# A change to a kernel

A Trainium2 kernel in raw Bass for eight cores. Each change is traced through the code before it is run; then its result is given, and at the end why.

## The inputs

From the reference program:

~~~python
D_MODEL = 2048
BATCH = 1
SEQ = 256
DEPTH = 1
D_MIX = D_MODEL
D_CONV = D_MIX // 2
CONV_GROUPS = 16
CONV_WIDTH = 3
D_MLSTM = D_MIX - D_CONV
MLSTM_HEADS = 4
MLSTM_HEAD_DIM = D_MLSTM // MLSTM_HEADS
MLSTM_CHUNK = 64
N_KEYS = 128
N_EXPERTS = N_KEYS * N_KEYS
PEER_HEADS = 8
PEER_TOPK = 16
D_KEY = 256
PEER_BLOCK = 128
EPS = 1e-6
D_IN_PROJ = 3 * D_CONV + 4 * D_MLSTM + 2 * MLSTM_HEADS
kernel_name = "hymba_conv_mlstm_peer_layer"
_drawn_inputs = setup_inputs
def setup_inputs(seed: int = 0) -> dict:
    key = jax.random.key(seed)
    ks = jax.random.split(key, 16)
    f32 = jnp.float32
    nrm = lambda k, shape, s: jax.random.normal(k, shape, f32) * s
    x = jax.random.normal(ks[0], (BATCH, SEQ, D_MODEL), f32)
    norm_mix_g = 1.0 + nrm(ks[1], (DEPTH, D_MODEL), 0.02)
    w_in = nrm(ks[2], (DEPTH, D_MODEL, D_IN_PROJ), D_MODEL ** -0.5)
    b_igate = nrm(ks[3], (DEPTH, MLSTM_HEADS), 0.1)
    b_fgate = jnp.linspace(3.0, 6.0, MLSTM_HEADS, dtype=f32)[None, :] + nrm(ks[4], (DEPTH, MLSTM_HEADS), 0.1)
    conv_w = nrm(ks[5], (DEPTH, CONV_WIDTH, D_CONV), CONV_WIDTH ** -0.5)
    mlstm_norm_g = 1.0 + nrm(ks[6], (DEPTH, D_MLSTM), 0.02)
    w_out = nrm(ks[7], (DEPTH, D_MIX, D_MODEL), D_MIX ** -0.5)
    norm_ffn_g = 1.0 + nrm(ks[8], (DEPTH, D_MODEL), 0.02)
    w_query = nrm(ks[9], (DEPTH, D_MODEL, PEER_HEADS * D_KEY), D_MODEL ** -0.5)
    sub_keys_1 = nrm(ks[10], (DEPTH, N_KEYS, D_KEY // 2), (D_KEY // 2) ** -0.5)
    sub_keys_2 = nrm(ks[11], (DEPTH, N_KEYS, D_KEY // 2), (D_KEY // 2) ** -0.5)
    expert_u = nrm(ks[12], (DEPTH, N_EXPERTS, D_MODEL), D_MODEL ** -0.5)
    expert_v = nrm(ks[13], (DEPTH, N_EXPERTS, D_MODEL), PEER_HEADS ** -0.5)
    norm_final_g = 1.0 + nrm(ks[14], (D_MODEL,), 0.02)
    return {"x": x, "norm_mix_g": norm_mix_g, "w_in": w_in, "b_igate": b_igate,
            "b_fgate": b_fgate, "conv_w": conv_w, "mlstm_norm_g": mlstm_norm_g,
            "w_out": w_out, "norm_ffn_g": norm_ffn_g, "w_query": w_query,
            "sub_keys_1": sub_keys_1, "sub_keys_2": sub_keys_2, "expert_u": expert_u,
            "expert_v": expert_v, "norm_final_g": norm_final_g}
def setup_inputs(seed=0):
    import zlib
    import numpy as np
    out = dict(_drawn_inputs(seed))
    spreads = {}
    factors = {'b_igate': 200.0, 'mlstm_norm_g': 11.384, 'norm_final_g': 21.516, 'norm_ffn_g': 11.915}
    for name, (base, spread) in spreads.items():
        noise = np.random.default_rng([zlib.crc32(name.encode()), seed]).standard_normal(out[name].shape)
        drawn = base * np.exp(spread * noise) if base else spread * noise
        out[name] = __import__('jax').numpy.asarray(drawn.astype(out[name].dtype))
    for name, factor in factors.items():
        out[name] = (out[name] * factor).astype(out[name].dtype)
    return out
~~~

## The kernel

This version passes the check below. Parts that the changes do not touch are left out, as marked.

~~~python
from contextlib import ExitStack
import concourse.bass as bass
from concourse import mybir
ALU = mybir.AluOpType
ACT = mybir.ActivationFunctionType
AX_X = mybir.AxisListType.X
F32 = mybir.dt.float32
U32 = mybir.dt.uint32
P = 128
CORES = 8
EPS = 1e-6
LOWEST = -3.4028234663852886e38
FAR = 1e30
EXP_FLOOR = -200.0
T, D = 256, 2048
OWN = T // CORES
C = D // P
UC = C // 2
NH, DH = 4, 256
DC, DM = 1024, 1024
NK, DK = 128, 128
PH, TOPK = 8, 16
HALF = TOPK // 2
BLOCK = D // 4
UW = 2048
MATRICES = (("q", 8), ("k", 8), ("cx", 8), ("cc", 8), ("v", 8), ("cb", 8), ("o", 8), ("out", 16),
            ("query0", 8), ("query1", 8))
FIRST = {}
WEIGHT_TILES = 0
for _name, _n in MATRICES:
    FIRST[_name] = WEIGHT_TILES
    WEIGHT_TILES += _n
SLOTS = 16
SHARES = 4
NAMED_BANKS = ((4, 7, 6, 4), (4, 5, 6, 7))
SPREAD_BANKS = (5, 7)
SMALL = {}
SMALL_W = 0
# ... lines 39 to 42 left out
def hybrid_layer(nc, x, small, gains, weights, expert_u, expert_v, out):
    with ExitStack() as ctx:
        def sb(name, shape, dt=F32):
            return ctx.enter_context(nc.sbuf_tensor(name, shape, dt))
        def sem(name):
            return ctx.enter_context(nc.semaphore(name))
# ... lines 49 to 53 left out
        G = work[:, 0:D]
        GT = work[:, D:2 * D].rearrange("p (k m) -> p k m", m=P)
# ... lines 56 to 61 left out
        place = sb("place", [P, T])
        part = lambda name: smalls[:, SMALL[name]]
        same_token, iota16 = part("same_token"), place[:, 0:TOPK]
# ... lines 65 to 68 left out
        rows = sb("rows", [P, 7, T])
        Z, E, LF, F_SUM, A, ONES, VALID = (rows[:, i, :] for i in range(7))
        SEEN_BIAS = rows[:, 3, :]
# ... lines 72 to 75 left out
        mixT = sb("mixT", [P, C, OWN])
        x1, xn2, u_nat = G[:, 0:BLOCK], G[:, BLOCK:2 * BLOCK], G[:, 3 * BLOCK:4 * BLOCK]
        xn2T = G[:, 2 * BLOCK:3 * BLOCK].rearrange("p (c m) -> p c m", m=P)
# ... lines 79 to 85 left out
        X_SQ, X_MS, X_ROOT, X_INV, X_TMP = (col(2 * i, 2) for i in range(5))
        M_MAX, F_OWN, M_T, LIMIT, NQ, DEN = (col(10 + i) for i in range(6))
        SQ, MS, ROOT, INV, TMP, WARM, EPS_COL, TOKEN_AHEAD = (col(16 + i) for i in range(8))
        area = x_nat[:, :, :].rearrange("p a d -> p (a d)")
        taken = [0]
        def after_window(words):
            taken[0] += words
            assert taken[0] <= 2 * D
            return area[:, taken[0] - words:taken[0]]
        pairs = lambda n: after_window(2 * n).rearrange("p (s n) -> p s n", s=2)
# ... lines 96 to 100 left out
        match = after_window(2 * TOPK * TOPK).rearrange("p (s k a) -> p s k a", s=2, a=TOPK)
        idx_f = pairs(TOPK)
        gate, dots, acts = pairs(TOPK), pairs(TOPK), pairs(TOPK)
        total = after_window(2)
        spread = after_window(2 * TOPK * OWN).rearrange("p (g k t) -> p g k t", g=2, t=OWN)
        idx, v_idx = sb("idx", [P, 2, TOPK], U32), sb("v_idx", [P, 2, TOPK], U32)
        unused = after_window(TOPK)
        own_spot, count = after_window(TOPK), after_window(TOPK * OWN)
        used = after_window(TOPK)
        nonzero = match.rearrange("p s k a -> p (s k a)").rearrange("p (k t) -> p k t", t=OWN)
        per_share = lambda: after_window(SHARES * TOPK).rearrange("p (r k) -> p r k", k=TOPK)
        four = lambda n: after_window(n * SHARES).rearrange("p (i r) -> p i r", r=SHARES)
        spot_i, spot_f, key, top_key = after_window(TOPK).bitcast(U32), after_window(TOPK), after_window(TOPK), after_window(HALF)
        share_key, share_i, share_acts, share = four(1), four(3).bitcast(U32), per_share(), four(1)
        alone, share_f, same_key = ([after_window(TOPK) for _ in range(3)], [four(3) for _ in range(3)],
                                    [per_share() for _ in range(3)])
        turned = sxT[:, :, :].rearrange("p k m -> p (k m)")
        named = (turned, work[:, D - TOPK:2 * D - TOPK])
        own_names, named_or_own = work[:, 2 * D - TOPK:2 * D], work[:, D - TOPK:2 * D]
        to_column = [t.rearrange("p (r n) -> p r n", r=SHARES) for t in (turned, work[:, D:2 * D], turned)]
        to_row = [rows[:, 2 * i:2 * i + 2, :].rearrange("p a t -> p (a t)").rearrange("p (r m) -> p r m", m=P)
                  for i in range(3)]
        products = [xnT[:, i * UC:(i + 1) * UC, :].rearrange("p k t -> p (k t)") for i in range(2)]
        ps = ctx.enter_context(nc.psum_tensor("ps", [P, 8, 512], F32))
        flat = ps[:, :, :].rearrange("p b n -> p (b n)")
# ... lines 126 to 157 left out
        s_done, s_copied, soft_in, soft_out, idx_ready, acts_ready, v_idx_ready, spread_ready = (
            sem("s_done"), sem("s_copied"), sem("soft_in"), sem("soft_out"), sem("idx_ready"), sem("acts_ready"),
            sem("v_idx_ready"), sem("spread_ready"))
        idx_named, names_copied, shares_found, routes_ready, shares_ready, main_ready, mixed = (
            sem("idx_named"), sem("names_copied"), sem("shares_found"), sem("routes_ready"), sem("shares_ready"),
            sem("main_ready"), sem("mixed"))
        spots_known = sem("spots_known")
        y_sum_done, y_root_done, out_ready = (
            sem("y_sum_done"), sem("y_root_done"), sem("out_ready"))
        def slot(n):
            return n % SLOTS
        def wait_landed(eng, n):
            if n < WEIGHT_TILES:
                eng.wait_ge(landed[slot(n)], 16 * (n // SLOTS + 1))
            else:
                eng.wait_ge(gathered[slot(n)], 16 * ((n - WEIGHT_TILES) // SLOTS + 1))
        def u_tile(g, k):
            return WEIGHT_TILES + TOPK * g + k
        def v_tile(g, k):
            return u_tile(g, k) + 2 * TOPK
        def last_of(name):
            return FIRST[name] + dict(MATRICES)[name]
        def free_slot(eng, n):
            before = n - SLOTS
            if before < 0:
                return
            if before < WEIGHT_TILES:
                eng.wait_ge(tile_used, before + 1)
                return
            m = before - WEIGHT_TILES
            if m < 2 * TOPK:
                eng.wait_ge(dotted, m + 1)
            else:
                eng.wait_ge(summed, m - 2 * TOPK + 1)
        with nc.Block() as block:
            @block.sync
            def _(sp):
                for a in range(2):
                    sp.dma_start(x_nat[:, a, :], x[a * P:(a + 1) * P, :]).then_inc(x_landed[a], 16)
                for n in range(WEIGHT_TILES):
                    free_slot(sp, n)
                    sp.dma_start(ring[:, slot(n), :], weights[n]).then_inc(landed[slot(n)], 16)
                sp.wait_ge(out_ready, 1)
                sp.dma_start(out[:, 0:T], x1[:, 0:T]).then_inc(out_stored, 16)
                sp.wait_ge(out_stored, 16)
                sp.wait_ge(rest_stored, 16)
            @block.gpsimd
            def _(pool):
                pool.memset(ident, 0.0).then_inc(constants, 1)
                pool.iota(place[:, :], [[1, T]], base=0, channel_multiplier=0,
                          allow_small_or_imprecise_dtypes=True).then_inc(constants, 1)
                pool.wait_ge(constants, 2)
                pool.affine_select(out=ident, in_=ident, compare_op=ALU.not_equal, fill=1.0, base=0,
                                   pattern=[[-1, P]], channel_multiplier=1).then_inc(constants, 1)
                pool.wait_ge(small_landed, 16)
                for g in range(2):
                    src = part("gate_w").rearrange("p (k n) -> p k n", k=C)[:, :, g * NH:(g + 1) * NH]
                    nc.gpsimd.tensor_copy(gate_w[:, g, :, :].rearrange("p k (h t) -> p k h t", h=NH),
                                          src.unsqueeze(3).broadcast_to([P, C, NH, OWN])).then_inc(gate_w_ready, 1)
                pool.wait_ge(sx_done, 4)
                pool.iota(own_spot, [[P, TOPK]], base=P, channel_multiplier=1,
                          allow_small_or_imprecise_dtypes=True).then_inc(spots_known, 1)
                pool.iota(count, [[1, TOPK * OWN]], base=0, channel_multiplier=0,
                          allow_small_or_imprecise_dtypes=True).then_inc(spots_known, 1)
                def routes(i):
                    pool.wait_ge(shares_found, i + 1)
                    pool.wait_ge(spots_known, 2)
                    for r in range(SHARES):
                        last = nc.gpsimd.tensor_scalar(to_row[i][:, r, :], place[:, 0:P], share_f[i][:, 1, r:r + 1], None, ALU.is_equal)
                    last.then_inc(routes_ready, 1)
                    for r in range(SHARES):
                        last = nc.gpsimd.tensor_scalar(to_column[i][:, r, :], count, share_f[i][:, 2, r:r + 1], None, ALU.is_equal)
                    last.then_inc(routes_ready, 1)
                for g in range(2):
                    for k in range(TOPK):
                        if g == 1 and k == HALF:
                            routes(1)
                        if k % HALF == 0:
                            pool.wait_ge(idx_ready, 2 * g + k // HALF + 1)
                        n = u_tile(g, k)
                        free_slot(pool, n)
                        pool.indirect_dma_start(
                            ring[:, slot(n), :], None, expert_u,
                            bass.IndirectOffsetOnAxis(ap=idx[:, g, k:k + 1], axis=0))\
                            .then_inc(gathered[slot(n)], 16)
                    if g == 1:
                        pool.wait_ge(mixed, 1)
                    routes(2 * g)
                for g in range(2):
                    pool.wait_ge(v_idx_ready, g + 1)
                    for k in range(TOPK):
                        n = v_tile(g, k)
                        free_slot(pool, n)
                        pool.indirect_dma_start(
                            ring[:, slot(n), :], None, expert_v,
                            bass.IndirectOffsetOnAxis(ap=v_idx[:, g, k:k + 1], axis=0),
                            bounds_check=NK * NK - 1, oob_is_err=False).then_inc(gathered[slot(n)], 16)
            @block.tensor
            def _(pe):
                def weight_tile(n):
                    wait_landed(pe, n)
                    return ring[:, slot(n), :]
                def project(name, lhs, groups, bank, after=None):
                    rows_of, width = P // groups, 1024 // groups
                    for i in range(8):
                        w = weight_tile(FIRST[name] + i)
                        for kk in range(2):
                            k = 2 * i + kk
                            for g in range(groups):
                                last = nc.tensor.matmul(
                                    ps[g * rows_of:(g + 1) * rows_of, bank, 0:width], lhs(k, g),
                                    w[:, kk * 1024 + g * width:kk * 1024 + (g + 1) * width],
                                    start=k == 0, stop=k == C - 1)
                        last.then_inc(tile_used, 1)
                        if after is not None and i in after:
                            after[i]()
                own = lambda k, g: xnT[:, k, T - OWN:T]
                own_and_before = lambda k, g: xnT[:, k, T - 64:T]
                pe.wait_ge(constants, 3)
# ... lines 277 to 307 left out
                def turn_G(j):
                    pe.wait_ge(G_copied, j + 1)
                    if j >= 2:
                        pe.wait_ge(GT_ready, j - 1)
                    for c in range(4):
                        last = nc.tensor.transpose(ps[:, 2 + j % 2, c * P:(c + 1) * P],
                                                   G[:, j * BLOCK + c * P:j * BLOCK + (c + 1) * P], ident)
                    last.then_inc(G_turned, 1)
# ... lines 316 to 374 left out
                for bank in (5, 7):
                    nc.tensor.matmul(ps[:, bank, 0:1], same_token, SQ, start=True, stop=True).then_inc(sum_done, 1)
                pe.wait_ge(xn2_ready, 1)
                for c in range(4):
# ... lines 379 to 383 left out
                last.then_inc(rep_done, 1)
                def name_quarter(g, i):
                    pe.wait_ge(idx_ready, 2 * g + i // 2 + 1)
                    bank = NAMED_BANKS[g][i]
                    for k in range(4):
                        last = nc.tensor.matmul(ps[:, bank, k * P:(k + 1) * P],
                                                idx_f[:, g, 4 * i + k:4 * i + k + 1].broadcast_to([P, P]), ident,
                                                start=True, stop=True)
                    last.then_inc(idx_named, 1)
                def name_first_half():
                    pe.wait_ge(s_copied, 1)
                    name_quarter(0, 0)
                    name_quarter(0, 1)
                def name_second_half():
                    name_quarter(0, 2)
                    pe.wait_ge(names_copied, 1)
                    name_quarter(0, 3)
                pe.wait_ge(xn2T_ready, 1)
                for g in range(2):
                    project(f"query{g}", lambda k, h: xn2T[:, k % 4, k // 4 * OWN:(k // 4 + 1) * OWN], NH, 4 + g,
                            after=({}, {4: name_first_half, 5: name_second_half})[g])
                    pe.wait_ge(q_copied, g + 2)
                    for c in range(2):
                        last = nc.tensor.transpose(ps[:, 4 + g, T + c * P:T + (c + 1) * P],
# ... lines 408 to 411 left out
                        last = nc.tensor.matmul(ps[:, 7 - g, s * NK:(s + 1) * NK], qT[:, s, :], keys[:, s, :],
                                                start=True, stop=True)
                    last.then_inc(s_done, 1)
                pe.wait_ge(names_copied, 4)
                pe.wait_ge(s_copied, 2)
                for i in range(4):
                    name_quarter(1, i)
                pe.wait_ge(names_copied, 5)
                nc.tensor.matmul(ps[:, 4, :], ident, x1, start=True, stop=False, skip_group_check=True)
                def main_part(g, start, stop):
                    pe.wait_ge(main_ready, g + 1)
                    return nc.tensor.matmul(ps[:, SPREAD_BANKS[g], :], ident,
                                            spread[:, g, :, :].rearrange("p k t -> p (k t)"), start=start, stop=stop,
                                            skip_group_check=True)
                def shared_part(i, start, stop):
                    pe.wait_ge(shares_ready, i + 1)
                    for r in range(SHARES):
                        last = nc.tensor.matmul(ps[:, SPREAD_BANKS[(i + 1) // 2], :], to_row[i][:, r, :], to_column[i][:, r, :],
                                                start=start and r == 0, stop=stop and r == SHARES - 1,
                                                skip_group_check=True)
                    return last
                pe.wait_ge(names_copied, 8)
                main_part(0, True, False)
                shared_part(0, False, True).then_inc(mixed, 1)
                shared_part(1, True, False)
                for g in range(2):
                    pe.wait_ge(spread_ready, g + 1)
                    for k in range(TOPK):
                        if g == 0 and k == 4:
                            shared_part(2, False, False)
                            main_part(1, False, True).then_inc(mixed, 1)
                        v = weight_tile(v_tile(g, k))
                        for b in range(4):
# ... lines 445 to 449 left out
                for bank in (5, 7):
                    nc.tensor.matmul(ps[:, bank, 0:1], same_token, SQ, start=True, stop=True).then_inc(y_sum_done, 1)
            @block.scalar
            def _(act):
# ... lines 454 to 501 left out
                act.wait_ge(tile_used, last_of("cb"))
                nc.scalar.activation(cb_sb, ps[:, 1, 0:T], ACT.Copy).then_inc(cb_copied, 1)
                act.wait_ge(tile_used, last_of("o"))
                nc.scalar.activation(sig_o, ps[:, 3, 0:DH], ACT.Sigmoid).then_inc(o_ready, 1)
# ... lines 506 to 508 left out
                nc.scalar.activation(xn2, x1, ACT.Square, accum_out=SQ).then_inc(squared, 1)
                act.wait_ge(sum_done, 1)
                nc.scalar.activation(ROOT, ps[:, 5, 0:1], ACT.Sqrt, scale=1.0 / D, bias=EPS_COL).then_inc(root_done, 1)
                for g in range(2):
                    act.wait_ge(tile_used, last_of(f"query{g}"))
                    nc.scalar.activation(q_sb[:, :], ps[:, 4 + g, 0:T], ACT.Copy).then_inc(q_copied, 1)
                    act.wait_ge(s_done, g + 1)
                    nc.scalar.activation(scores[:, :, :].rearrange("p s n -> p (s n)"), ps[:, 7 - g, 0:2 * NK], ACT.Copy)\
                        .then_inc(s_copied, 1)
                    act.wait_ge(soft_in, g + 1)
                    nc.scalar.activation(gate[:, g, :], gate[:, g, :], ACT.Exp).then_inc(soft_out, 1)
                    for i in range(4):
                        act.wait_ge(idx_named, 4 * g + i + 1)
                        nc.scalar.activation(named[g][:, i * BLOCK:(i + 1) * BLOCK], ps[:, NAMED_BANKS[g][i], :], ACT.Copy)\
                            .then_inc(names_copied, 1)
                for g in range(2):
                    act.wait_ge(dotted, TOPK * (g + 1))
                    nc.scalar.activation(acts[:, g, :], dots[:, g, :], ACT.Gelu).then_inc(acts_ready, 1)
                    act.wait_ge(mixed, g + 1)
                    nc.scalar.activation(spread[:, g, :, :].rearrange("p k t -> p (k t)"), ps[:, SPREAD_BANKS[g], :], ACT.Copy)\
                        .then_inc(spread_ready, 1)
                nc.scalar.activation(WARM, WARM, ACT.Sqrt)
                act.wait_ge(summed, 2 * TOPK)
                nc.scalar.activation(xn2, ps[:, 4, :], ACT.Square, accum_out=SQ).then_inc(squared, 1)
                act.wait_ge(y_sum_done, 1)
                nc.scalar.activation(ROOT, ps[:, 5, 0:1], ACT.Sqrt, scale=1.0 / D, bias=EPS_COL).then_inc(y_root_done, 1)
                act.wait_ge(out_ready, 2)
                act.dma_start(out[:, T:], x1[:, T:]).then_inc(rest_stored, 16)
            @block.vector
            def _(dve):
                steps = [0]
                def chain(ins):
                    steps[0] += 1
                    ins.then_inc(dve_step, 1)
                    dve.wait_ge(dve_step, steps[0])
                def inverse_root(ms, root, inv, tmp):
                    chain(nc.vector.reciprocal(inv, root))
                    chain(nc.vector.scalar_tensor_tensor(out=tmp, in0=inv, scalar=-0.5, in1=inv, op0=ALU.mult, op1=ALU.mult))
                    chain(nc.vector.tensor_tensor(tmp, tmp, ms, ALU.mult))
                    chain(nc.vector.scalar_tensor_tensor(out=inv, in0=tmp, scalar=1.5, in1=inv, op0=ALU.add, op1=ALU.mult))
# ... lines 549 to 612 left out
                def tap(w, dst):
                    return nc.vector.tensor_tensor(dst, uT[:, :, 30 + w:30 + w + OWN],
                                                   taps[:, w, :].unsqueeze(2).broadcast_to([P, 8, OWN]), ALU.mult)
# ... lines 616 to 639 left out
                def inverse_root_of_mean(summed_up, rooted):
                    dve.wait_ge(summed_up, 2)
                    chain(nc.vector.tensor_scalar(MS, ps[:, 7, 0:1], 1.0 / D, EPS, ALU.mult, ALU.add))
                    dve.wait_ge(rooted, 1)
                    chain(nc.vector.reciprocal(INV, ROOT))
                    chain(nc.vector.scalar_tensor_tensor(out=TMP, in0=INV, scalar=MS, in1=INV, op0=ALU.mult, op1=ALU.mult))
                    chain(nc.vector.tensor_scalar(TMP, TMP, -0.5, 1.5, ALU.mult, ALU.add))
# ... lines 647 to 655 left out
                def top8(groups):
                    for src, values, places, _ in groups:
                        last = nc.vector.max(values[:, 0:HALF], src)
                    chain(last)
                    for src, values, places, _ in groups:
                        last = nc.vector.max_index(places[:, 0:HALF], values[:, 0:HALF], src)
                    return last
                def next8(groups):
                    for src, values, _, spare in groups:
                        last = nc.vector.match_replace(spare, values[:, 0:HALF], src, LOWEST)
                    chain(last)
                    for _, values, _, spare in groups:
                        last = nc.vector.max(values[:, HALF:], spare)
                    chain(last)
                    for _, values, places, spare in groups:
                        last = nc.vector.max_index(places[:, HALF:], values[:, HALF:], spare)
                    return last
# ... lines 673 to 686 left out
                def query_turned(g):
                    dve.wait_ge(q_turned, g + 2)
                    nc.vector.tensor_copy(qT[:, :, :].rearrange("p c m -> p (c m)"), ps[:, 4 + g, T:2 * T])\
                        .then_inc(qT_ready, 1)
                def choose(g):
                    dve.wait_ge(s_copied, g + 1)
                    by_key = [(scores[:, s, :], top_v[:, s, :], top_i[:, s, :], left[:, s, 0:NK]) for s in range(2)]
                    chain(top8(by_key))
                    chain(next8(by_key))
                    chain(nc.vector.tensor_tensor(cand.rearrange("p (a b) -> p a b", b=TOPK),
                                                  top_v[:, 0, :].unsqueeze(2).broadcast_to([P, TOPK, TOPK]),
                                                  top_v[:, 1, :].unsqueeze(1).broadcast_to([P, TOPK, TOPK]), ALU.add))
                    nc.vector.tensor_copy(top_f, top_i)
                    by_pair = [(cand, best_v, best_i, left[:, 0, :])]
                    chain(top8(by_pair))
                    experts_of(g, 0)
                    chain(next8(by_pair))
                    experts_of(g, 1)
                    nc.vector.tensor_scalar(gate[:, g, :], best_v[:, :], best_v[:, 0:1], None, ALU.subtract)\
                        .then_inc(soft_in, 1)
                    dve.wait_ge(soft_out, g + 1)
                    chain(nc.vector.tensor_reduce(total[:, g:g + 1], gate[:, g, :], AX_X, ALU.add))
                    chain(nc.vector.reciprocal(total[:, g:g + 1], total[:, g:g + 1]))
                    chain(nc.vector.tensor_scalar(gate[:, g, :], gate[:, g, :], total[:, g:g + 1], None, ALU.mult))
                def dot(g, k):
                    n = u_tile(g, k)
                    done = TOPK * g + k
                    if done >= 2:
                        dve.wait_ge(dotted, done - 1)
                    wait_landed(dve, n)
                    u = ring[:, slot(n), :]
                    nc.vector.scalar_tensor_tensor(out=products[k % 2], in0=u, scalar=1.0, in1=x_rep, op0=ALU.mult, op1=ALU.mult,
                                                   accum_out=dots[:, g, k:k + 1]).then_inc(dotted, 1)
                def find_shares(i):
                    dve.wait_ge(names_copied, (4, 8, 8)[i])
                    table = (named[0], named_or_own, named[1])[i]
                    for half in (slice(0, HALF), slice(HALF, TOPK)):
                        last = nc.vector.max_index(spot_i[:, half], idx_f[:, i // 2, half], table)
                    chain(last)
                    chain(nc.vector.tensor_scalar(spot_f, spot_i, float(P), None, ALU.add))
                    if i != 1:
                        dve.wait_ge(spots_known, 1)
                        chain(nc.vector.tensor_tensor(key, spot_f, own_spot, ALU.not_equal))
                        chain(nc.vector.tensor_tensor(key, key, spot_f, ALU.mult))
                    else:
                        chain(nc.vector.scalar_tensor_tensor(out=key, in0=spot_f, scalar=float(P + TOPK * P),
                                                             in1=spot_f, op0=ALU.is_lt, op1=ALU.mult))
                        chain(nc.vector.tensor_tensor(key, key, alone[0], ALU.mult))
                    chain(nc.vector.max(top_key, key))
                    chain(nc.vector.tensor_scalar(share_key[:, 0, :], top_key[:, 0:SHARES], 0.5, None, ALU.max))
                    nc.vector.tensor_scalar(alone[i], key, share_key[:, 0, SHARES - 1:SHARES], None, ALU.is_lt)
                    nc.vector.tensor_tensor(same_key[i], key.unsqueeze(1).broadcast_to([P, SHARES, TOPK]),
                                            share_key[:, 0, :].unsqueeze(2).broadcast_to([P, SHARES, TOPK]), ALU.is_equal)
                    chain(nc.vector.tensor_copy(share_i[:, 2, :], share_key[:, 0, :]))
                    nc.vector.tensor_scalar(share_i[:, 0, :], share_i[:, 2, :], 7, None, ALU.logical_shift_right)
                    chain(nc.vector.tensor_scalar(share_i[:, 1, :], share_i[:, 2, :], P - 1, None, ALU.bitwise_and))
                    chain(nc.vector.tensor_copy(share_f[i][:, 0:2, :], share_i[:, 0:2, :]))
                    nc.vector.tensor_scalar(share_f[i][:, 2, :], share_f[i][:, 0, :], float(OWN), TOKEN_AHEAD, ALU.mult, ALU.add)\
                        .then_inc(shares_found, 1)
                def give_shares(i):
                    chain(nc.vector.tensor_tensor(share_acts, same_key[i],
                                                  acts[:, i // 2, :].unsqueeze(1).broadcast_to([P, SHARES, TOPK]), ALU.mult))
                    chain(nc.vector.tensor_reduce(share[:, 0, :], share_acts, AX_X, ALU.add))
                    dve.wait_ge(routes_ready, 2 * (i + 1))
                    nc.vector.tensor_tensor(to_row[i], to_row[i], share[:, 0, :].unsqueeze(2).broadcast_to([P, SHARES, P]),
                                            ALU.mult).then_inc(shares_ready, 1)
                def weigh(g):
                    dve.wait_ge(acts_ready, g + 1)
                    chain(nc.vector.tensor_tensor(acts[:, g, :], acts[:, g, :], gate[:, g, :], ALU.mult))
                    lists = ((0, 1), (2,))[g]
                    for i in lists:
                        give_shares(i)
                    for i in lists:
                        chain(nc.vector.tensor_tensor(acts[:, g, :], acts[:, g, :], alone[i], ALU.mult))
                    nc.vector.tensor_tensor(spread[:, g, :, :], acts[:, g, :].unsqueeze(2).broadcast_to([P, TOPK, OWN]),
                                            same_token[:, 0:OWN].unsqueeze(1).broadcast_to([P, TOPK, OWN]), ALU.mult)\
                        .then_inc(main_ready, 1)
                def pick_rows(g):
                    dve.wait_ge(spread_ready, g + 1)
                    chain(nc.vector.tensor_scalar(nonzero, spread[:, g, :, :], 0.0, None, ALU.not_equal))
                    chain(nc.vector.tensor_reduce(used, nonzero, AX_X, ALU.max))
                    chain(nc.vector.tensor_scalar(unused, used, 0.0, float(NK * NK), ALU.is_equal, ALU.mult))
                    nc.vector.tensor_tensor(v_idx[:, g, :], unused, idx[:, g, :], ALU.add).then_inc(v_idx_ready, 1)
                query_turned(0)
                choose(0)
                nc.vector.tensor_copy(own_names, idx_f[:, 0, :])
                chain(nc.vector.scalar_tensor_tensor(out=cand[:, 0:OWN], in0=place[:, 0:OWN], scalar=-float(OWN),
                                                     in1=same_token[:, 0:OWN], op0=ALU.add, op1=ALU.mult))
                chain(nc.vector.tensor_reduce(TOKEN_AHEAD, cand[:, 0:OWN], AX_X, ALU.add))
                find_shares(0)
                query_turned(1)
                choose(1)
                dve.wait_ge(rep_done, 1)
                for k in range(4):
                    dot(0, k)
                find_shares(1)
                find_shares(2)
                for k in range(4, TOPK):
                    dot(0, k)
                dot(1, 0)
                weigh(0)
                dot(1, 1)
                dot(1, 2)
                pick_rows(0)
                for k in range(3, TOPK):
                    dot(1, k)
                weigh(1)
                pick_rows(1)
                dve.wait_ge(squared, 2)
                chain(nc.vector.tensor_tensor(x1, ps[:, 4, :], g_final[:, :], ALU.mult))
                inverse_root_of_mean(y_sum_done, y_root_done)
                for half in (slice(0, T), slice(T, 2 * T)):
                    nc.vector.tensor_scalar(x1[:, half], x1[:, half], INV, TMP, ALU.mult, ALU.mult).then_inc(out_ready, 1)
def build_program():
    nc = bass.Bass("TRN2", target_bir_lowering=False)
    dram = lambda name, shape, kind="ExternalInput": nc.dram_tensor(name, shape, F32, kind=kind).ap()
    hybrid_layer(nc, dram("x_window", (T, D)), dram("small", (P, SMALL_W)), dram("gains", (4, 2 * BLOCK + P)),
                 dram("weights", (WEIGHT_TILES, P, UW)), dram("expert_u", (NK * NK, D)), dram("expert_v", (NK * NK, D)),
                 dram("out", (P, BLOCK), "ExternalOutput"))
    return nc
# ... lines 807 to 812 left out
    def two_chunks(w):
        return w.reshape(8, 2, P, 1024).transpose(0, 2, 1, 3).reshape(8, P, UW)
# ... lines 815 to 848 left out
~~~

## The check

Each version is built for the chip and then run in the instruction-level simulator with its race detector on. The run must end, and the outputs must be finite and agree with the reference within bounds. A version can fail by a data race, a semaphore race, a deadlock, NaN or inf, wrong values, a read of memory that it has not written, or a refusal by the build. The simulator fills memory that was never written with NaN and refuses most reads of bytes that still belong to an earlier tile.

## Change 1, to the kernel above

~~~diff
--- before.py
+++ after.py
@@ -32,7 +32,8 @@
     WEIGHT_TILES += _n
 SLOTS = 16
 SHARES = 4
-NAMED_BANKS = ((4, 7, 6, 4), (4, 5, 6, 7))
+NAMED_BANKS = (4, 7, 5, 6)
+COUNT_BANK = 6
 SPREAD_BANKS = (5, 7)
 SMALL = {}
 SMALL_W = 0
@@ -104,10 +105,9 @@
         total = after_window(2)
         spread = after_window(2 * TOPK * OWN).rearrange("p (g k t) -> p g k t", g=2, t=OWN)
         idx, v_idx = sb("idx", [P, 2, TOPK], U32), sb("v_idx", [P, 2, TOPK], U32)
-        unused = after_window(TOPK)
+        unused, sharers, kept = after_window(TOPK), after_window(TOPK), after_window(TOPK)
         own_spot, count = after_window(TOPK), after_window(TOPK * OWN)
-        used = after_window(TOPK)
-        nonzero = match.rearrange("p s k a -> p (s k a)").rearrange("p (k t) -> p k t", t=OWN)
+        beyond = pairs(TOPK)
         per_share = lambda: after_window(SHARES * TOPK).rearrange("p (r k) -> p r k", k=TOPK)
         four = lambda n: after_window(n * SHARES).rearrange("p (i r) -> p i r", r=SHARES)
         spot_i, spot_f, key, top_key = after_window(TOPK).bitcast(U32), after_window(TOPK), after_window(TOPK), after_window(HALF)
@@ -161,7 +161,8 @@
         idx_named, names_copied, shares_found, routes_ready, shares_ready, main_ready, mixed = (
             sem("idx_named"), sem("names_copied"), sem("shares_found"), sem("routes_ready"), sem("shares_ready"),
             sem("main_ready"), sem("mixed"))
-        spots_known = sem("spots_known")
+        spots_known, counted, beyond_ready, apart_ready = (
+            sem("spots_known"), sem("counted"), sem("beyond_ready"), sem("apart_ready"))
         y_sum_done, y_root_done, out_ready = (
             sem("y_sum_done"), sem("y_root_done"), sem("out_ready"))
         def slot(n):
@@ -219,19 +220,9 @@
                           allow_small_or_imprecise_dtypes=True).then_inc(spots_known, 1)
                 pool.iota(count, [[1, TOPK * OWN]], base=0, channel_multiplier=0,
                           allow_small_or_imprecise_dtypes=True).then_inc(spots_known, 1)
-                def routes(i):
-                    pool.wait_ge(shares_found, i + 1)
-                    pool.wait_ge(spots_known, 2)
-                    for r in range(SHARES):
-                        last = nc.gpsimd.tensor_scalar(to_row[i][:, r, :], place[:, 0:P], share_f[i][:, 1, r:r + 1], None, ALU.is_equal)
-                    last.then_inc(routes_ready, 1)
-                    for r in range(SHARES):
-                        last = nc.gpsimd.tensor_scalar(to_column[i][:, r, :], count, share_f[i][:, 2, r:r + 1], None, ALU.is_equal)
-                    last.then_inc(routes_ready, 1)
+                wait_landed(pool, FIRST["query1"] + 5)
                 for g in range(2):
                     for k in range(TOPK):
-                        if g == 1 and k == HALF:
-                            routes(1)
                         if k % HALF == 0:
                             pool.wait_ge(idx_ready, 2 * g + k // HALF + 1)
                         n = u_tile(g, k)
@@ -240,9 +231,6 @@
                             ring[:, slot(n), :], None, expert_u,
                             bass.IndirectOffsetOnAxis(ap=idx[:, g, k:k + 1], axis=0))\
                             .then_inc(gathered[slot(n)], 16)
-                    if g == 1:
-                        pool.wait_ge(mixed, 1)
-                    routes(2 * g)
                 for g in range(2):
                     pool.wait_ge(v_idx_ready, g + 1)
                     for k in range(TOPK):
@@ -257,7 +245,7 @@
                 def weight_tile(n):
                     wait_landed(pe, n)
                     return ring[:, slot(n), :]
-                def project(name, lhs, groups, bank, after=None):
+                def project(name, lhs, groups, bank):
                     rows_of, width = P // groups, 1024 // groups
                     for i in range(8):
                         w = weight_tile(FIRST[name] + i)
@@ -269,8 +257,6 @@
                                     w[:, kk * 1024 + g * width:kk * 1024 + (g + 1) * width],
                                     start=k == 0, stop=k == C - 1)
                         last.then_inc(tile_used, 1)
-                        if after is not None and i in after:
-                            after[i]()
                 own = lambda k, g: xnT[:, k, T - OWN:T]
                 own_and_before = lambda k, g: xnT[:, k, T - 64:T]
                 pe.wait_ge(constants, 3)
@@ -384,24 +370,16 @@
                 last.then_inc(rep_done, 1)
                 def name_quarter(g, i):
                     pe.wait_ge(idx_ready, 2 * g + i // 2 + 1)
-                    bank = NAMED_BANKS[g][i]
+                    if g == 1:
+                        pe.wait_ge(names_copied, i + 1)
                     for k in range(4):
-                        last = nc.tensor.matmul(ps[:, bank, k * P:(k + 1) * P],
+                        last = nc.tensor.matmul(ps[:, NAMED_BANKS[i], k * P:(k + 1) * P],
                                                 idx_f[:, g, 4 * i + k:4 * i + k + 1].broadcast_to([P, P]), ident,
                                                 start=True, stop=True)
                     last.then_inc(idx_named, 1)
-                def name_first_half():
-                    pe.wait_ge(s_copied, 1)
-                    name_quarter(0, 0)
-                    name_quarter(0, 1)
-                def name_second_half():
-                    name_quarter(0, 2)
-                    pe.wait_ge(names_copied, 1)
-                    name_quarter(0, 3)
                 pe.wait_ge(xn2T_ready, 1)
                 for g in range(2):
-                    project(f"query{g}", lambda k, h: xn2T[:, k % 4, k // 4 * OWN:(k // 4 + 1) * OWN], NH, 4 + g,
-                            after=({}, {4: name_first_half, 5: name_second_half})[g])
+                    project(f"query{g}", lambda k, h: xn2T[:, k % 4, k // 4 * OWN:(k // 4 + 1) * OWN], NH, 4 + g)
                     pe.wait_ge(q_copied, g + 2)
                     for c in range(2):
                         last = nc.tensor.transpose(ps[:, 4 + g, T + c * P:T + (c + 1) * P],
@@ -412,10 +390,10 @@
                         last = nc.tensor.matmul(ps[:, 7 - g, s * NK:(s + 1) * NK], qT[:, s, :], keys[:, s, :],
                                                 start=True, stop=True)
                     last.then_inc(s_done, 1)
-                pe.wait_ge(names_copied, 4)
                 pe.wait_ge(s_copied, 2)
-                for i in range(4):
-                    name_quarter(1, i)
+                for g in range(2):
+                    for i in range(4):
+                        name_quarter(g, i)
                 pe.wait_ge(names_copied, 5)
                 nc.tensor.matmul(ps[:, 4, :], ident, x1, start=True, stop=False, skip_group_check=True)
                 def main_part(g, start, stop):
@@ -430,14 +408,25 @@
                                                 start=start and r == 0, stop=stop and r == SHARES - 1,
                                                 skip_group_check=True)
                     return last
+                def count_sharers(i, start, stop):
+                    pe.wait_ge(routes_ready, i + 1)
+                    for r in range(SHARES):
+                        last = nc.tensor.matmul(ps[:, COUNT_BANK, :], to_row[i][:, r, :], to_column[i][:, r, :],
+                                                start=start and r == 0, stop=stop and r == SHARES - 1,
+                                                skip_group_check=True)
+                    last.then_inc(counted, 1)
                 pe.wait_ge(names_copied, 8)
+                count_sharers(0, True, True)
+                pe.wait_ge(beyond_ready, 1)
+                count_sharers(1, True, False)
                 main_part(0, True, False)
                 shared_part(0, False, True).then_inc(mixed, 1)
                 shared_part(1, True, False)
+                count_sharers(2, False, True)
                 for g in range(2):
                     pe.wait_ge(spread_ready, g + 1)
                     for k in range(TOPK):
-                        if g == 0 and k == 4:
+                        if g == 0 and k == HALF:
                             shared_part(2, False, False)
                             main_part(1, False, True).then_inc(mixed, 1)
                         v = weight_tile(v_tile(g, k))
@@ -509,24 +498,44 @@
                 nc.scalar.activation(xn2, x1, ACT.Square, accum_out=SQ).then_inc(squared, 1)
                 act.wait_ge(sum_done, 1)
                 nc.scalar.activation(ROOT, ps[:, 5, 0:1], ACT.Sqrt, scale=1.0 / D, bias=EPS_COL).then_inc(root_done, 1)
+                def copy_names(g):
+                    for i in range(4):
+                        act.wait_ge(idx_named, 4 * g + i + 1)
+                        nc.scalar.activation(named[g][:, i * BLOCK:(i + 1) * BLOCK], ps[:, NAMED_BANKS[i], :], ACT.Copy)\
+                            .then_inc(names_copied, 1)
+                def routes(i):
+                    act.wait_ge(shares_found, (1, 3, 3)[i])
+                    act.wait_ge(spots_known, 2)
+                    for r in range(SHARES):
+                        nc.scalar.activation(to_row[i][:, r, :], place[:, 0:P], ACT.Abs,
+                                             bias=share_f[i][:, 1, r:r + 1]).then_inc(apart_ready, 1)
+                        nc.scalar.activation(to_column[i][:, r, :], count, ACT.Abs,
+                                             bias=share_f[i][:, 2, r:r + 1]).then_inc(apart_ready, 1)
+                    act.wait_ge(apart_ready, 2 * SHARES * (i + 1))
+                    nc.scalar.activation(to_row[i], to_row[i], ACT.Relu, scale=-1.0, bias=ONES[:, 0:1])
+                    nc.scalar.activation(to_column[i], to_column[i], ACT.Relu, scale=-1.0, bias=ONES[:, 0:1])\
+                        .then_inc(routes_ready, 1)
                 for g in range(2):
                     act.wait_ge(tile_used, last_of(f"query{g}"))
                     nc.scalar.activation(q_sb[:, :], ps[:, 4 + g, 0:T], ACT.Copy).then_inc(q_copied, 1)
                     act.wait_ge(s_done, g + 1)
                     nc.scalar.activation(scores[:, :, :].rearrange("p s n -> p (s n)"), ps[:, 7 - g, 0:2 * NK], ACT.Copy)\
                         .then_inc(s_copied, 1)
+                    if g == 1:
+                        copy_names(0)
                     act.wait_ge(soft_in, g + 1)
                     nc.scalar.activation(gate[:, g, :], gate[:, g, :], ACT.Exp).then_inc(soft_out, 1)
-                    for i in range(4):
-                        act.wait_ge(idx_named, 4 * g + i + 1)
-                        nc.scalar.activation(named[g][:, i * BLOCK:(i + 1) * BLOCK], ps[:, NAMED_BANKS[g][i], :], ACT.Copy)\
-                            .then_inc(names_copied, 1)
+                copy_names(1)
+                routes(0)
+                routes(1)
                 for g in range(2):
                     act.wait_ge(dotted, TOPK * (g + 1))
                     nc.scalar.activation(acts[:, g, :], dots[:, g, :], ACT.Gelu).then_inc(acts_ready, 1)
                     act.wait_ge(mixed, g + 1)
                     nc.scalar.activation(spread[:, g, :, :].rearrange("p k t -> p (k t)"), ps[:, SPREAD_BANKS[g], :], ACT.Copy)\
                         .then_inc(spread_ready, 1)
+                    if g == 0:
+                        routes(2)
                 nc.scalar.activation(WARM, WARM, ACT.Sqrt)
                 act.wait_ge(summed, 2 * TOPK)
                 nc.scalar.activation(xn2, ps[:, 4, :], ACT.Square, accum_out=SQ).then_inc(squared, 1)
@@ -740,58 +749,67 @@
                     chain(nc.vector.tensor_copy(share_i[:, 2, :], share_key[:, 0, :]))
                     nc.vector.tensor_scalar(share_i[:, 0, :], share_i[:, 2, :], 7, None, ALU.logical_shift_right)
                     chain(nc.vector.tensor_scalar(share_i[:, 1, :], share_i[:, 2, :], P - 1, None, ALU.bitwise_and))
-                    chain(nc.vector.tensor_copy(share_f[i][:, 0:2, :], share_i[:, 0:2, :]))
-                    nc.vector.tensor_scalar(share_f[i][:, 2, :], share_f[i][:, 0, :], float(OWN), TOKEN_AHEAD, ALU.mult, ALU.add)\
+                    chain(nc.vector.tensor_scalar(share_f[i][:, 0:2, :], share_i[:, 0:2, :], -1.0, None, ALU.mult))
+                    nc.vector.tensor_scalar(share_f[i][:, 2, :], share_f[i][:, 0, :], float(OWN), TOKEN_AHEAD, ALU.mult, ALU.subtract)\
                         .then_inc(shares_found, 1)
                 def give_shares(i):
                     chain(nc.vector.tensor_tensor(share_acts, same_key[i],
                                                   acts[:, i // 2, :].unsqueeze(1).broadcast_to([P, SHARES, TOPK]), ALU.mult))
                     chain(nc.vector.tensor_reduce(share[:, 0, :], share_acts, AX_X, ALU.add))
-                    dve.wait_ge(routes_ready, 2 * (i + 1))
+                    dve.wait_ge(counted, i + 1)
                     nc.vector.tensor_tensor(to_row[i], to_row[i], share[:, 0, :].unsqueeze(2).broadcast_to([P, SHARES, P]),
                                             ALU.mult).then_inc(shares_ready, 1)
+                def look_beyond(g):
+                    dve.wait_ge(counted, (1, 3)[g])
+                    chain(nc.vector.tensor_reduce(sharers, ps[:, COUNT_BANK, :].rearrange("p (k t) -> p k t", t=OWN), AX_X, ALU.max))
+                    nc.vector.tensor_scalar(beyond[:, g, :], sharers, 0.0, float(NK * NK), ALU.is_equal, ALU.mult)\
+                        .then_inc(beyond_ready, 1)
                 def weigh(g):
+                    lists = ((0, 1), (2,))[g]
                     dve.wait_ge(acts_ready, g + 1)
                     chain(nc.vector.tensor_tensor(acts[:, g, :], acts[:, g, :], gate[:, g, :], ALU.mult))
-                    lists = ((0, 1), (2,))[g]
+                    of = acts[:, g, :]
+                    for i in lists:
+                        chain(nc.vector.tensor_tensor(kept, of, alone[i], ALU.mult))
+                        of = kept
+                    chain(nc.vector.scalar_tensor_tensor(out=unused, in0=kept, scalar=0.0, in1=beyond[:, g, :],
+                                                         op0=ALU.is_equal, op1=ALU.mult))
+                    nc.vector.tensor_tensor(v_idx[:, g, :], unused, idx[:, g, :], ALU.add).then_inc(v_idx_ready, 1)
+                    nc.vector.tensor_tensor(spread[:, g, :, :], kept.unsqueeze(2).broadcast_to([P, TOPK, OWN]),
+                                            same_token[:, 0:OWN].unsqueeze(1).broadcast_to([P, TOPK, OWN]), ALU.mult)\
+                        .then_inc(main_ready, 1)
                     for i in lists:
                         give_shares(i)
-                    for i in lists:
-                        chain(nc.vector.tensor_tensor(acts[:, g, :], acts[:, g, :], alone[i], ALU.mult))
-                    nc.vector.tensor_tensor(spread[:, g, :, :], acts[:, g, :].unsqueeze(2).broadcast_to([P, TOPK, OWN]),
-                                            same_token[:, 0:OWN].unsqueeze(1).broadcast_to([P, TOPK, OWN]), ALU.mult)\
-                        .then_inc(main_ready, 1)
-                def pick_rows(g):
-                    dve.wait_ge(spread_ready, g + 1)
-                    chain(nc.vector.tensor_scalar(nonzero, spread[:, g, :, :], 0.0, None, ALU.not_equal))
-                    chain(nc.vector.tensor_reduce(used, nonzero, AX_X, ALU.max))
-                    chain(nc.vector.tensor_scalar(unused, used, 0.0, float(NK * NK), ALU.is_equal, ALU.mult))
-                    nc.vector.tensor_tensor(v_idx[:, g, :], unused, idx[:, g, :], ALU.add).then_inc(v_idx_ready, 1)
                 query_turned(0)
                 choose(0)
                 nc.vector.tensor_copy(own_names, idx_f[:, 0, :])
                 chain(nc.vector.scalar_tensor_tensor(out=cand[:, 0:OWN], in0=place[:, 0:OWN], scalar=-float(OWN),
                                                      in1=same_token[:, 0:OWN], op0=ALU.add, op1=ALU.mult))
                 chain(nc.vector.tensor_reduce(TOKEN_AHEAD, cand[:, 0:OWN], AX_X, ALU.add))
-                find_shares(0)
                 query_turned(1)
                 choose(1)
                 dve.wait_ge(rep_done, 1)
-                for k in range(4):
+                dot(0, 0)
+                find_shares(0)
+                dot(0, 1)
+                dot(0, 2)
+                find_shares(1)
+                for k in range(3, 7):
                     dot(0, k)
-                find_shares(1)
                 find_shares(2)
-                for k in range(4, TOPK):
+                for k in range(7, 12):
+                    dot(0, k)
+                look_beyond(0)
+                for k in range(12, TOPK):
                     dot(0, k)
                 dot(1, 0)
                 weigh(0)
-                dot(1, 1)
-                dot(1, 2)
-                pick_rows(0)
-                for k in range(3, TOPK):
+                for k in range(1, 12):
+                    dot(1, k)
+                look_beyond(1)
+                for k in range(12, TOPK):
                     dot(1, k)
                 weigh(1)
-                pick_rows(1)
                 dve.wait_ge(squared, 2)
                 chain(nc.vector.tensor_tensor(x1, ps[:, 4, :], g_final[:, :], ALU.mult))
                 inverse_root_of_mean(y_sum_done, y_root_done)
~~~

### Trace

1. The diff, hunk by hunk.
   - Constants: one `NAMED_BANKS = (4, 7, 5, 6)` and `COUNT_BANK = 6`.
   - Window: `sharers`, `kept` and `beyond` are added; `used` and `nonzero` go.
   - Semaphores: `counted`, `beyond_ready`, `apart_ready` are added.
   - GpSimd: `routes`, its calls and a `mixed` wait go; a `wait_landed` on query1 tile 5 is added.
   - TensorE `project`: the `after` hooks go.
   - TensorE naming: all eight quarters now follow the queries, with `names_copied` waits for g = 1.
   - TensorE counting: `count_sharers` is added in bank 6; `shared_part(2)` moves to k = 8.
   - ScalarE: `copy_names` and `routes` (Abs, then Relu) are added. They touch `to_row`, `to_column`, `share_f` and `ONES`.
   - VectorE: `share_f` is negated, `look_beyond` replaces `pick_rows`, `weigh` is reordered, and the dot schedule changes.

2. Window space. The growth is 16 + 16 + 32 - 16 = 48 words. The printed allocations after the omitted lines come to about 2,690 of 4,096 words. The lines for `scores`, `top_v`, `cand` and others are left out, so the total cannot be formed; the growth is small.

3. Does the GpSimd wait resolve? `FIRST["query1"]` is 80, so n = 85, slot 5, and the wait is `landed[5] >= 96`. Tiles 5, 21, 37, 53, 69 and 85 give six increments of 16, so 96 is the final value. SP's own loop issues tile 85 without depending on anything GpSimd does after this wait. The wait closes.

4. Naming banks. PE waits `s_copied` 2 before any quarter. By then both score banks (7, then 6) have been copied, and `s_done` 2 follows the reads of query banks 4 and 5. Quarters of g = 1 reuse the same banks and wait `names_copied` i+1, which is ScalarE's copy of quarter i of g = 0. ScalarE runs `copy_names(0)` before waiting `soft_in` 2, and those quarters need only `idx_ready` 1 and 2. No cycle arises here.

5. Bank 6 as the count bank. `count_sharers(0)` runs after `names_copied` 8, so the last name copy out of bank 6 is finished. VectorE reads it at `counted` 1. PE waits `beyond_ready` 1 before `count_sharers(1)` restarts the bank. `count_sharers(2)` then accumulates with start false, and `look_beyond(1)` waits `counted` 3. No writer meets a reader.

6. Negated routes. `share_f` row 1 is -m, and row 2 is -32r - TOKEN_AHEAD. So `Abs(place - m)` is 0 at m and at least 1 elsewhere. `Relu(-|d| + 1)` is 1 at m and 0 elsewhere on integers, provided the bias is 1. An empty share has r = 0 and gives a negative column, so every count lies at least 1 away. The arithmetic matches the old `is_equal` as long as `ONES[:, 0:1]` holds 1 on all partitions. The line that fills it is left out.

7. Lifetimes of the route buffers. `to_column[0]` and `named[0]` are both `turned`. `routes(0)` waits `shares_found` 1, after `find_shares(0)` read the names. `to_column[1]` overlaps `named_or_own`, and `routes(1)` waits `shares_found` 3, after lists 1 and 2 have read it. `to_column[2]` is `turned` again; `routes(2)` follows `mixed` 1, when PE has finished `shared_part(0)`. These three close.

8. Is `ONES` still alive at each Relu? The views are `Z, E, LF, F_SUM, A, ONES, VALID = rows[:, i, :]`, so `ONES` is `rows[:, 5, :]`. `to_row[i]` is `rows[:, 2 * i:2 * i + 2, :]`.
   - i = 0 covers rows 0 and 1; i = 1 covers rows 2 and 3. Both leave row 5 alone.
   - i = 2 covers rows 4 and 5. Flattened to 512 words and cut into 128-word shares, r = 2 begins at word 256, which is `rows[:, 5, 0]`.

   So `to_row[2][:, 2, 0]` and `ONES[:, 0:1]` are the same four bytes on each partition. The old routes used `is_equal` and never read `ONES`, so the overlap did no harm.

9. `routes(2)` by hand. The Abs for r = 2 writes `|0 + share_f[2][:, 1, 2]|`, which is m of the third share, into that word. The `apart_ready >= 24` wait orders all eight Abs writes before the Relus. Then `activation(to_row[i], to_row[i], ACT.Relu, scale=-1.0, bias=ONES[:, 0:1])` takes bias m instead of 1. That gives a tent of height m in place of a one-hot row. The instruction also overwrites its own bias word, with Relu(-m + m) = 0.

10. The next instruction is `activation(to_column[i], to_column[i], ACT.Relu, ..., bias=ONES[:, 0:1])`. It reads the word the previous Relu just wrote. Is there a wait between them? The first Relu carries no `then_inc`, and the two lines are adjacent; `apart_ready` counts only the Abs writes. The Trainium skill's Vector engine page states that a same-engine read after write is not made safe by program order. It reports a stale read when a ScalarE accumulator output feeds the next op's `scale` operand, with a semaphore as a remedy. The kernel itself pays that price with `chain` and `apart_ready`. The pair is therefore an unordered write and read of `rows[:, 5, 0]`, met on every schedule that reaches `routes(2)`.

11. Does anything stop the kernel before `routes(2)`?
    - VectorE: `find_shares(0)` needs `names_copied` 4, reached in g = 1 on ScalarE. Lists 1 and 2 need 8, from `copy_names(1)`. `look_beyond(0)` needs `counted` 1, after `routes(0)`.
    - ScalarE: `routes(1)` needs `shares_found` 3, reached before dot 7. Gelu needs `dotted` 16, which follows `look_beyond(0)`; that needs only `routes(0)`.
    - PE: `main_part(0)` and `shared_part(0)` need `weigh(0)`. Its second `give_shares` needs `counted` 2, given before `main_part(0)`. So `mixed` reaches 1 and `routes(2)` runs.

    No deadlock precedes it.

12. Remaining places.
    - PE waits `routes_ready` 3 after `shared_part(1)`, and ScalarE supplies it after the first spread copy.
    - `shared_part(2)` at k = 8 needs `weigh(1)`, hence all 32 dots. The first v gathers wait on `dotted` 17 upward, while every u gather is issued earlier on GpSimd, so the dots do not depend on later v tiles.
    - `give_shares` waits `counted` i+1, so PE has read `to_row[i]` before VectorE scales it.
    - The GpSimd `mixed` wait guarded only the removed `routes(2)`.
    - Abs and Relu on ScalarE take SBUF operands and a `[P, 1]` bias, which are legal.

13. Weighing. One fault stands: `to_row[2]` lies over `ONES`. It shows in two forms. The third list's routes take wrong values, which a comparison would catch only at the end. The second Relu of `routes(2)` reads its bias beside the first Relu's write with no semaphore between, which the race detector should meet while the kernel runs. The race comes first. If same-engine accesses on ScalarE were treated as ordered, wrong values would remain. The forecast is a data race on `rows[:, 5, 0]`.

Verdict before the run: it fails with a data race (chance of passing: 4 in 100).

### Result

The version failed with a data race.

~~~text
RaceCondition: Single-core race (core 0)
READ(rows) without proper synchronization with prior op WRITE(rows) which is Activation instruction #81, but this READ is only synchronized with Activation instructions through #80.
Prior Instruction I-1687 : ACT Activation out=[dt.float32@rows_set+1024:[[1792, 128], [1, 512]]] in=[dt.float32@rows_set+1024:[[1792, 128], [1, 512]], dt.float32@rows_set+1280:[[1792, 128], [1, 1]], -1, 0] func=ActivationFunctionType.Relu 
Current Instruction I-1688 : ACT Activation out=[dt.float32@sxT_set:[[2048, 128], [1, 2048]]] in=[dt.float32@sxT_set:[[2048, 128], [1, 2048]], dt.float32@rows_set+1280:[[1792, 128], [1, 1]], -1, 0] func=ActivationFunctionType.Relu  update:S[routes_ready]++1
~~~

## Trying a fix

Steps 8 to 10 found this fault. I-1687, Activation #81, is the `to_row[2]` Relu: its output from byte 1024, 512 words, covers byte 1280, which is `ONES[:, 0:1]`. I-1688, the `to_column[2]` Relu, reads that bias; synchronization reaches only #80.

~~~diff
--- before.py
+++ after.py
@@ -513,6 +513,6 @@
                                              bias=share_f[i][:, 2, r:r + 1]).then_inc(apart_ready, 1)
                     act.wait_ge(apart_ready, 2 * SHARES * (i + 1))
-                    nc.scalar.activation(to_row[i], to_row[i], ACT.Relu, scale=-1.0, bias=ONES[:, 0:1])
-                    nc.scalar.activation(to_column[i], to_column[i], ACT.Relu, scale=-1.0, bias=ONES[:, 0:1])\
+                    nc.scalar.activation(to_row[i], to_row[i], ACT.Relu, scale=-1.0, bias=place[:, 1:2])
+                    nc.scalar.activation(to_column[i], to_column[i], ACT.Relu, scale=-1.0, bias=place[:, 1:2])\
                         .then_inc(routes_ready, 1)
                 for g in range(2):
~~~

The GpSimd iota makes `place[:, 1:2]` 1.0 on every partition, and `spots_known` 2 already orders it before `routes`. `place` is a tensor of its own, so no route write meets the bias, and both Relus get 1. No space or semaphore is added. The third list's counting in bank 6 and `weigh(1)` closed when recounted, but they run unseen after the old stop, and left-out lines may hide another fault. The weight is on passing. Chance of passing: 86 in 100.

The patched version passed the check.

The run confirms that, with the bias taken from `place[:, 1:2]`, the order and values pass; the patched version was not run on a chip. It cures the fault and gives up nothing of the change. `to_row[2]` still lies over `ONES`, so a read of `ONES` added after `routes(2)` would meet the fault again. The cause's "from byte 1024" and "byte 1280" are wrong: the offsets count fp32 elements, since the row step 1792 is 7 × 256.

## Why change 1 failed

The rule that decides the case is that program order on ScalarE does not order a read after a write; a wait that covers the write, or an explicit drain, does. The detector applies it, and the Trainium skill's Vector engine page agrees: it measured a ScalarE accumulator output read stale as the next op's `scale`. Before the change the routes compared with `is_equal` on GpSimd and read no constant from `rows`.

A chip would be harmed whichever way the read fell: the Abs has already replaced the 1 with a distance, so on every partition where that distance is not 1 the first Relu takes a wrong bias, and the second takes either that distance or the 0 written over it (not run).

The trace in hindsight. The forecast was right. Step 8 decided it, by placing `ONES[:, 0:1]` on word 256 of `to_row[2]`, and step 10 found the unordered pair. Step 9 holds as well.

Step 6 made its arithmetic depend on the left-out line that fills `ONES`; the patched version rests on the printed iota instead. Step 2 could not total the window, but the version was built and ran, so the allocations fit. The result bears out step 11, which found nothing that stops the kernel earlier, and the patched version's pass bears out steps 5, 7 and 12 for what follows.

To carry over. When a change makes an instruction take a constant from a shared buffer as a bias, lay every view of that buffer written before or beside it over the constant's address, including views whose old code never read the constant.
